# A change to a kernel

A Trainium2 kernel in Tile for eight cores. Each change is traced through the code before it is run; then its result is given, and at the end why.

## The inputs

From the reference program:

~~~python
D_MODEL = 1024
BATCH = 1
SEQ = 2048
DEPTH = 1
D_PLE = 256
GRID_W = 64
D_NA = D_MODEL // 2
NA_HEADS = 8
NA_HEAD_DIM = D_NA // NA_HEADS
NA_WIN_H = 8
NA_WIN_W = 16
NA_QBLOCK_W = 16
NA_KBLOCK_W = 32
NA_BIAS_H = 2 * NA_WIN_H - 1
NA_BIAS_W = 2 * NA_WIN_W - 1
D_ML = D_MODEL - D_NA
ML_HEADS = 4
ML_HEAD_DIM = D_ML // ML_HEADS
ML_CONV = 5
ML_CHUNK = 128
N_GATES = 4 * ML_HEADS
D_IN = 3 * D_NA + 4 * D_ML + N_GATES
D_MIX = D_NA + D_ML
N_GROUPS = 4
EXPERTS_PER_GROUP = 8
N_EXPERTS = N_GROUPS * EXPERTS_PER_GROUP
TOP_K = 2
D_EXPERT = 512
MOE_BLOCK = 128
EPS = 1e-6
NEG_INF = -1e30
kernel_name = 'hybrid_na2d_mlstm_hmoe_encoder'
_drawn_inputs = setup_float32
def setup_float32(seed: int = 0) -> dict:
    key = jax.random.key(0)
    ks = jax.random.split(key, 26)
    f32 = jnp.float32
    def nrm(k, shape, scale):
        return jax.random.normal(k, shape, f32) * scale
    def gain(k, shape):
        return 1.0 + nrm(k, shape, 0.02)
    f_bias = jnp.linspace(3.0, 6.0, ML_HEADS, dtype=f32)
    b_gate = jnp.concatenate([
        nrm(ks[2], (DEPTH, ML_HEADS), 0.1),
        f_bias + nrm(ks[3], (DEPTH, ML_HEADS), 0.1),
        nrm(ks[4], (DEPTH, ML_HEADS), 0.1),
        f_bias + nrm(ks[5], (DEPTH, ML_HEADS), 0.1)], axis=-1)
    return {
        'x': nrm(ks[0], (BATCH, SEQ, D_MODEL), 1.0),
        'p': nrm(ks[1], (DEPTH, BATCH, SEQ, D_PLE), 1.0),
        'w_in': nrm(ks[6], (DEPTH, D_MODEL, D_IN), D_MODEL ** -0.5),
        'b_gate': b_gate,
        'conv_w': nrm(ks[7], (DEPTH, ML_CONV, 2 * D_ML), ML_CONV ** -0.5),
        'conv_b': nrm(ks[8], (DEPTH, 2 * D_ML), 0.02),
        'rpb': nrm(ks[9], (DEPTH, NA_HEADS, NA_BIAS_H, NA_BIAS_W), 0.1),
        'g_na': gain(ks[10], (DEPTH, D_NA)),
        'g_ml': gain(ks[11], (DEPTH, D_ML)),
        'w_out': nrm(ks[12], (DEPTH, D_MIX, D_MODEL), D_MIX ** -0.5),
        'g_mix': gain(ks[13], (DEPTH, D_MODEL)),
        'g_moe': gain(ks[14], (DEPTH, D_MODEL)),
        'w_route_group': nrm(ks[15], (DEPTH, D_MODEL, N_GROUPS), D_MODEL ** -0.5),
        'b_route_group': nrm(ks[16], (DEPTH, N_GROUPS), 0.01),
        'w_route_expert': nrm(ks[17], (DEPTH, D_MODEL, N_EXPERTS), D_MODEL ** -0.5),
        'b_route_expert': nrm(ks[18], (DEPTH, N_EXPERTS), 0.01),
        'w_exp_gate': nrm(ks[19], (DEPTH, N_EXPERTS, D_MODEL, D_EXPERT), D_MODEL ** -0.5),
        'w_exp_up': nrm(ks[20], (DEPTH, N_EXPERTS, D_MODEL, D_EXPERT), D_MODEL ** -0.5),
        'w_exp_down': nrm(ks[21], (DEPTH, N_EXPERTS, D_EXPERT, D_MODEL), D_EXPERT ** -0.5),
        'g_ple': gain(ks[22], (DEPTH, D_MODEL)),
        'w_ple': nrm(ks[23], (DEPTH, D_PLE, D_MODEL), D_PLE ** -0.5),
        'w_ple_gate': nrm(ks[24], (DEPTH, D_MODEL, D_MODEL), D_MODEL ** -0.5),
        'g_final': gain(ks[25], (D_MODEL,)),
    }
def setup_float32(seed=0):
    import zlib
    import numpy as np
    out = dict(_drawn_inputs(seed))
    spreads = {}
    factors = {'conv_b': 5.146,
     'g_na': 8.677,
     'g_ml': 16.028,
     'b_route_group': 29.642,
     'b_route_expert': 15.853,
     'g_ple': 64.0,
     'g_final': 7.855,
     'g_moe': 4.965}
    for name, (base, spread) in spreads.items():
        noise = np.random.default_rng([zlib.crc32(name.encode()), seed]).standard_normal(out[name].shape)
        drawn = base * np.exp(spread * noise) if base else spread * noise
        out[name] = jnp.asarray(drawn.astype(out[name].dtype))
    for name, factor in factors.items():
        out[name] = (out[name] * factor).astype(out[name].dtype)
    return out
def setup_inputs():
    return {k: jnp.asarray(v).astype(jnp.bfloat16) for k, v in setup_float32(0).items()}
~~~

## The kernel

This version passes the check below. Parts that the changes do not touch are left out, as marked.

~~~python
import math
from contextlib import ExitStack
import numpy as np
import ml_dtypes
import concourse.bass as bass
from concourse import mybir
from concourse.masks import make_identity
from concourse.kernels.custom_comms.mesh import tile_mesh_allgather_device, tile_mesh_einops_device, MESH_ALLTOALL_FLAT_PATTERN
dt = mybir.dt
AF = mybir.ActivationFunctionType
OP = mybir.AluOpType
AX = mybir.AxisListType
BF, F16, F32, F32R, I32 = dt.bfloat16, dt.float16, dt.float32, dt.float32r, dt.int32
NPBF = ml_dtypes.bfloat16
GRP = [list(range(8))]
# ... lines 16 to 24 left out
def _np_consts():
# ... lines 26 to 29 left out
    for rt, R in enumerate((0, 8, 24)):
        for ct, j in enumerate((0, 1, 3)):
            kr0 = KR0[R // 8]
            for n in range(16):
                for l in range(32):
                    kr, kc = kr0 + n, KB[j] + l
                    r, cc = R + qr, 16 * j + qc
                    rs = np.clip(r - 4, 0, 24)
                    cs = np.clip(cc - 8, 0, 48)
# ... lines 39 to 48 left out
def kernel(tc, ins, outs, dbg=None):
    nc = tc.nc
    out = outs[0]
    consts = _np_consts()
    pid = nc.partition_id()
    head = pid // 2
# ... lines 55 to 67 stand in the diff
    utab = dram("utab", [23, 64], BF)
    es = ExitStack()
    with es:
        cst = es.enter_context(tc.tile_pool(name="cst", bufs=1))
        ps = es.enter_context(tc.psum_pool(name="ps", bufs=1))
        keep = es.enter_context(tc.tile_pool(name="keep", bufs=1))
        def big(d=F32, n=512):
            return ps.tile([128, n], d, name="pbig", tag="big", bufs=4)
        def ptr(d=BF, n=1024):
            return ps.tile([128, n], d, name="ptr", tag="tr", bufs=2)
        def psm(p, n, d=F32):
# ... lines 79 to 88 stand in the diff
        def load_x(j):
# ... lines 90 to 109 stand in the diff
        V.tensor_copy(idb[:], idf[:])
        idh = cst.tile([128, 128], F16, name="idh")
        V.tensor_copy(idh[:], idf[:])
        onesf = cst.tile([128, 128], F32, name="onesf")
        V.memset(onesf[:], 1.0)
        mhalf = cst.tile([128, 16], F32, name="mhalf")
        V.memset(mhalf[:], -0.5)
        iof = cst.tile([128, 128], F32, name="iof")
        G.iota(iof[:], pattern=[[1, 128]], base=0, channel_multiplier=0, allow_small_or_imprecise_dtypes=True)
        tokid = cst.tile([128, 16], F32, name="tokid")
        G.iota(tokid[:], pattern=[[128, 16]], base=1, channel_multiplier=1, allow_small_or_imprecise_dtypes=True)
        def rsqrt_mean(dst, src, n, cols):
# ... lines 122 to 186 stand in the diff
        for a in range(2):
            for k in range(5):
                G.tensor_scalar(cdg[:, a, k, :], idf[:], cw[:, a, k:k + 1], None, OP.mult)
        zq = Z.tile([128, 2, 2052], F32R, name="zq")
        V.memset(zq[:, :, 0:2].bitcast(F32), 0.0)
        V.memset(zq[:, :, 2050:2052].bitcast(F32), 0.0)
        def conv(blk):
            lo = blk * 512
            for a in range(2):
                pcv = big()
                for k in range(5):
                    T.matmul(pcv[:], cdg[:, a, k, :], zq[:, a, lo + k:lo + k + 512], start=k == 0, stop=k == 4)
                th2 = Z.tile([128, 512], F32, name="th2", tag="th2", bufs=2)
                S.activation(th2[:], pcv[:], AF.Tanh, scale=0.5, bias=cbh[:, a:a + 1])
                G.tensor_scalar(th2[:], th2[:], 1.0, None, OP.add)
                V.scalar_tensor_tensor((qml, kml)[a][:, lo:lo + 512], pcv[:], cw[:, a, 5:6], th2[:], OP.add, OP.mult)
# ... lines 203 to 206 left out
        def na_tables():
            nc.scalar.dma_start(bias[:], nc.inline_tensor(consts["namask"], name="namask").ap().rearrange("p (a n l) -> p a n l", a=9, n=16))
            zt = Z.tile([23, 64], BF, name="zt")
            V.memset(zt[:], 0.0)
            nc.sync.dma_start(utab, zt[:])
            nc.sync.dma_start(utab[4:19, 16:47], ins["rpb"][0][bass.ds(pid, 1)].rearrange("o a b -> (o a) b"))
            Ur = Z.tile([128, 768], BF, name="Ur")
            for qr in range(8):
                src = bass.AP(utab.tensor, utab.offset + qr * 64, [[1, 16], [64, 16], [1, 48]])
                (nc.sync if qr % 2 else nc.scalar).dma_start(Ur[qr * 16:(qr + 1) * 16].rearrange("p (n l) -> p n l", n=16), src)
            Jb = Z.tile([128, 128], BF, name="Jb")
            nc.sync.dma_start(Jb[:], nc.inline_tensor(consts["flip"], name="flip").ap())
            U = Z.tile([128, 16, 48], BF, name="U")
            for hf in range(2):
                pu = big()
                T.matmul(pu[:, 0:384], Jb[:], Ur[:, hf * 384:(hf + 1) * 384], start=True, stop=True)
                V.tensor_copy(U[:, hf * 8:hf * 8 + 8, :], pu[:, 0:384].rearrange("p (n l) -> p n l", n=8))
            for rt in range(3):
                for ct in range(3):
                    r0 = 4 if rt == 0 else 0
                    nr = 12 if rt != 1 else 16
                    c0 = (16, 8, 0)[ct]
                    bt = bias[:, rt * 3 + ct, 0:nr, :]
                    G.tensor_tensor(bt, bt, U[:, r0:r0 + nr, c0:c0 + 32], OP.add)
        def vtiles(blk):
            for g in (2 * blk, 2 * blk + 1):
                pt = psm(128, 256, F16)
                for j in range(4):
                    T.transpose(pt[:, j * 64:(j + 1) * 64], vB[:, g, j, :], idh[0:64, 0:64])
                S.copy(Vt[:, g, :, :], pt[:].rearrange("p (j d) -> p j d", j=4))
        kv = kT[:].rearrange("p (r c) -> p r c", c=64)
        def na_group(R8, j):
            nr, kr0 = NR[R8], KR0[R8]
            n = nr * 32
            rt = (0, 1, 1, 2)[R8]
            ct = (0, 1, 1, 2)[j]
            pS = big()
            T.matmul(pS[:, :n], idb[:], bias[:, rt * 3 + ct, 0:nr, :], start=True, stop=False)
# ... lines 245 to 251 stand in the diff
            V.reciprocal(rc[:], sm[:])
            pt = ptr(F16, 512)
# ... lines 254 to 260 stand in the diff
                T.matmul(po[:], PT[:, t * 128:(t + 1) * 128], Vt[:, kr0 // 4 + t, j, :], start=t == 0, stop=t == nk - 1)
            os_ = NA.tile([128, 64], F32, name="os_", tag="os_", bufs=3)
            S.activation(os_[:], po[:], AF.Copy, scale=rc[:, 0:1])
# ... lines 264 to 271 stand in the diff
                stats(xt[:], ms[:, j:j + 1])
                pt = ptr(BF, 1024)
                for k in range(8):
                    T.transpose(pt[:, k * 128:(k + 1) * 128], xt[:, k * 128:(k + 1) * 128], idb[:])
                dst = aT[:, :, jj * 128:(jj + 1) * 128]
                src = pt[:].rearrange("p (k t) -> p k t", k=8)
                if jj % 2:
                    S.copy(dst, src)
                else:
                    V.tensor_copy(dst, src)
                if j + 4 < 16:
                    load_x(j + 4)
            b4 = slice(blk * 4, blk * 4 + 4)
            rsqrt_mean(rs[:, b4], ms[:, b4], 1024, 4)
            prb = big()
            for jj in range(4):
                j = blk * 4 + jj
# ... lines 289 to 296 stand in the diff
                for k in range(8):
                    T.matmul(pz[:], wA[:, k, m * 128:(m + 1) * 128], aT[:, k, :], start=k == 0, stop=k == 7)
                if m == 0:
                    bl = "p (r j c) -> p j r c"
                    qb = qT[:, t0:t0 + 512].rearrange("p (j r c) -> p j r c", j=4, r=8)
                    for jb in range(4):
                        V.scalar_tensor_tensor(qb[:, jb], pz[0:64, :].rearrange(bl, r=8, j=4)[:, jb], 0.125, rb[0:64, :].rearrange(bl, r=8, j=4)[:, jb], OP.mult, OP.mult)
                    V.tensor_tensor(kT[:, t0:t0 + 512], pz[64:128, :], rb[64:128, :], OP.mult)
                elif m == 3:
                    V.tensor_tensor(vT[:, t0:t0 + 512], pz[:], rb[:], OP.mult)
                    vr = vT[0:64, t0:t0 + 512].rearrange("p (r c) -> p r c", c=64)
                    for jb in range(4):
# ... lines 309 to 355 stand in the diff
            for d in range(2):
                for a, t in enumerate((GI, GF)):
                    for hh in range(1):
# ... lines 359 to 379 stand in the diff
            V.tensor_tensor_scan(bb[F_, :], onesf[F_, :], lf[F_, :], 0.0, OP.mult, OP.add)
            V.tensor_tensor_scan(bb[R_, ::-1], onesf[R_, :], lf[R_, ::-1], 0.0, OP.mult, OP.add)
# ... lines 382 to 388 stand in the diff
            V.tensor_copy(tot[F_, 1:2], pm[F_, 127:128])
            V.tensor_copy(tot[R_, 1:2], pm[R_, 0:1])
# ... lines 391 to 402 stand in the diff
            V.tensor_tensor_scan(mnew[:, 0:16], mr[:, 0:16], gr[:, 0:16], 0.0, OP.max, OP.add)
            V.tensor_tensor_scan(mnew[:, 32:48][:, ::-1], mr[:, 32:48][:, ::-1], gr[:, 32:48][:, ::-1], 0.0, OP.max, OP.add)
            V.tensor_copy(R3[:, 0, 1:16], mnew[:, 0:15])
            V.tensor_copy(R3[:, 0, 32:47], mnew[:, 33:48])
            V.tensor_tensor(R3[:, 1, :], gr, mnew[:], OP.subtract)
# ... lines 408 to 421 stand in the diff
                T.transpose(pcol[:, a * 48:(a + 1) * 48], t[:], idf[0:48, 0:48])
            V.tensor_copy(col[:].rearrange("p a b -> p (a b)"), pcol[:])
            V.tensor_tensor(ww[:, 0, :], col[:, 0, :], bc[:, 1, :], OP.add)
            V.tensor_tensor(ww[:, 1, :], bc[:, 0, :], col[:, 2, :], OP.subtract)
            V.tensor_tensor(ww[:, 2, :], col[:, 1, :], col[:, 2, :], OP.add)
# ... lines 427 to 432 stand in the diff
                pt = psm(128, 256, F16)
                for c in range(4):
                    c16 = g * 4 + c
                    T.transpose(pt[:, c * 64:(c + 1) * 64], vT[64:128, c16 * 128:(c16 + 1) * 128], idh[64:128, 64:128])
                S.copy(Va[:, g * 4:g * 4 + 4, 0:64], pt[:].rearrange("p (j d) -> p j d", j=4))
                pt = ptr(F16, 512)
# ... lines 439 to 462 left out
            B2 = mix.enter_context(tc.tile_pool(name="B2", bufs=1))
            num = B2.tile([128, 2, 16, 65], F32, name="num")
# ... lines 465 to 498 left out
            for j in range(4):
                na_group(3, j)
            a2a(na_rcv.rearrange("a b c -> (a b c)"), na_snd.rearrange("a b c -> (a b c)"))
            for g in range(1, 4):
                ml_group(g)
            dn = B2.tile([128, 2, 16], F32, name="dn")
            S.activation(dn[:], num[:, :, :, 64], AF.Abs)
            V.tensor_tensor(dn[:], dn[:], ww[:, 2, :].rearrange("p (a b) -> p a b", a=3)[:, 0:3:2, :], OP.max)
# ... lines 507 to 515 stand in the diff
        D = dst_.enter_context(tc.tile_pool(name="D", bufs=1))
        def bcast(pool, name, ap, n):
            t = pool.tile([128, n], BF, name=name)
            nc.scalar.dma_start(t[:], ap.partition_broadcast(128))
# ... lines 520 to 543 left out
        for k in range(8):
            if k % 2:
                S.copy(w_out[:, k], w_ob[:, k])
            else:
                G.tensor_copy(w_out[:, k], w_ob[:, k])
# ... lines 549 to 556 stand in the diff
            S.activation(junk[:], src, AF.Square, accum_out=m[:])
            r = C.tile([128, 1], F32, name="rs_" + tag, tag="rs_" + tag, bufs=2)
            rsqrt_mean(r[:], m[:], 1024, 1)
            return r
# ... lines 561 to 567 stand in the diff
            S.activation(sq[:], yn[h][:], AF.Square)
            ss = D.tile([128, 8], F32, name="ss", tag="ss", bufs=2)
            V.tensor_reduce(ss[:], sq[:], axis=AX.X, op=OP.add)
            r8 = D.tile([128, 8], F32, name="r8", tag="r8", bufs=2)
            rsqrt_mean(r8[:], ss[:], 64, 8)
            V.tensor_tensor(yn[h][:], yn[h][:], r8[:].unsqueeze(2).to_broadcast([128, 8, 64]), OP.mult)
            G.tensor_tensor(yn[h][:].rearrange("p a b -> p (a b)"), yn[h][:].rearrange("p a b -> p (a b)"), g_na[:], OP.mult)
# ... lines 575 to 584 left out
        def project(h, src, k0):
            pt = ptr(F32, 512)
# ... lines 587 to 598 left out
        V.tensor_tensor(sig_o[:], sig_o[:], g_ml[:].unsqueeze(1).to_broadcast([128, 2, 512]), OP.mult)
        wrt = D.tile([128, 8, 36], F32, name="wrt")
        V.tensor_tensor(wrt[:], wrs[:], gm8[:].unsqueeze(2).to_broadcast([128, 8, 36]), OP.mult)
        jtab = C.tile([128, 2, 32], F32, name="jtab")
        gtab = C.tile([128, 32], F32, name="gtab")
# ... lines 604 to 609 stand in the diff
            project(h, ym[h], 4)
            for n in range(2):
                V.tensor_tensor(h1[:, h, n * 512:(n + 1) * 512], pz[h][n][:], own[:, h, n * 512:(n + 1) * 512], OP.add)
# ... lines 613 to 619 stand in the diff
                for k in range(4):
                    T.transpose(pt[:, k * 128:(k + 1) * 128], h1[:, h, (q * 4 + k) * 128:(q * 4 + k + 1) * 128], idf[:])
                S.copy(hT[:, q * 4:q * 4 + 4, :].rearrange("p k t -> p (k t)"), pt[:])
            pl = psm(128, 36)
            for k in range(8):
# ... lines 625 to 631 stand in the diff
        def sc(name, n=1):
            return C.tile([128, 2, n], F32, name=name)
        lgg, lge = lg[:, :, 0:4], lg[:, :, 4:36]
        lem = sc("lem", 32)
        gm = sc("gm")
        V.tensor_reduce(gm[:], lgg, axis=AX.X, op=OP.max)
        pen = sc("pen", 4)
        V.tensor_tensor(pen[:], lgg, gm[:].to_broadcast([128, 2, 4]), OP.is_equal)
        V.tensor_scalar(pen[:], pen[:], 1.0, BIG, OP.subtract, OP.mult)
        for h in range(2):
            V.tensor_tensor(lem[:, h].rearrange("p (a b) -> p a b", a=4), lge[:, h].rearrange("p (a b) -> p a b", a=4), pen[:, h].unsqueeze(2).to_broadcast([128, 4, 8]), OP.add)
# ... lines 643 to 659 stand in the diff
        V.tensor_tensor(eg[:], lgg, gm[:].to_broadcast([128, 2, 4]), OP.subtract)
        S.activation(eg[:], eg[:], AF.Exp)
        V.tensor_reduce(sg[:], eg[:], axis=AX.X, op=OP.add)
# ... lines 663 to 665 left out
        S.activation(ee[:], dd[:], AF.Exp)
# ... lines 667 to 678 left out
        C2 = es.enter_context(tc.tile_pool(name="C2", bufs=1))
        pp = C2.tile([128, 2, 1024], BF, name="pp")
        w_pg = C2.tile([128, 8, 1024], BF, name="w_pg")
        Mx = es.enter_context(ExitStack())
        M = Mx.enter_context(tc.tile_pool(name="M", bufs=1))
# ... lines 684 to 694 left out
        for h in range(2):
            pt = ptr(BF, 1024)
            for k in range(2):
                T.transpose(pt[:, k * 128:(k + 1) * 128], pin[:, h, k * 128:(k + 1) * 128], idb[:])
            pT = M.tile([128, 2, 128], BF, name="pT", tag="pT", bufs=2)
            S.copy(pT[:].rearrange("p k t -> p (k t)"), pt[:, 0:256])
            for n in range(2):
                pq = big()
# ... lines 703 to 714 stand in the diff
        pf = psm(128, 128)
        mkf = mk[:].rearrange("p g t -> p (g t)")
        T.matmul(pf[:, 0:64], trib[:], mkf, start=True, stop=True)
        T.matmul(pf[:, 64:128], oneb[:], mkf, start=True, stop=True)
        pft = M.tile([128, 2, 4, 16], F32, name="pft")
# ... lines 720 to 786 left out
        def moe_xt(X):
            XT = M.tile([128, 8, 128], BF, name="XT", tag="XT", bufs=3)
            pt = ptr(BF, 1024)
# ... lines 790 to 793 left out
        def moe_gu(XT, er):
# ... lines 795 to 800 left out
            hid = M.tile([128, 512], BF, name="hid", tag="hid", bufs=2)
            V.tensor_tensor(hid[:], pu_[:], sl[:], OP.mult)
            return hid
        def moe_ht(hid, n):
            pt2 = ptr(BF, 512)
            for k in range(4):
                T.transpose(pt2[:, k * 128:(k + 1) * 128], hid[:, k * 128:(k + 1) * 128], idb[:])
# ... lines 808 to 813 stand in the diff
                T.matmul(pq[:], hT_[:, k, :], Wd[:, bass.ds(er, 1), k, n * 512:(n + 1) * 512].rearrange("p o f -> p (o f)"), start=k == 0, stop=k == 3)
            Y = M.tile([128, 512], BF, name="Y", tag="Y", bufs=3)
            if i % 2:
# ... lines 817 to 823 stand in the diff
        XTs = [moe_xt(Xs[0])]
        hids, hTs = [], []
        for i in range(NT_STATIC):
            if i + 1 < NT_STATIC:
                XTs.append(moe_xt(Xs[i + 1]))
            if i + 3 < NT_STATIC:
                Xs.append(moe_in(ix[:, 0, i + 3:i + 4]))
# ... lines 831 to 849 left out
        Mx.close()
        E = es.enter_context(tc.tile_pool(name="E", bufs=1))
        for n in range(2):
            for h in range(2):
                for a in range(2):
                    Yg = E.tile([128, 512], BF, name="Yg", tag="Yg", bufs=4)
# ... lines 856 to 886 stand in the diff
~~~

## The check

Each version is built for the chip and then run in the instruction-level simulator with its race detector on. The run must end, and the outputs must be finite and agree with the reference within bounds. A version can fail by a data race, a semaphore race, a deadlock, NaN or inf, wrong values, a read of memory that it has not written, or a refusal by the build. The simulator fills memory that was never written with NaN and refuses most reads of bytes that still belong to an earlier tile. Tile gives a tile its slot at its first write; tiles of one tag take their slots in the order in which the code first writes them, while other ready work may be reordered; a deadlock over slots is found when the kernel is built.

## Change 1, to the kernel above

~~~diff
--- before.py
+++ after.py
@@ -55,13 +55,10 @@
     V, S, G, T = nc.vector, nc.scalar, nc.gpsimd, nc.tensor
     def dram(name, shape, d):
         return nc.dram_tensor(name, shape, d).ap()
-    gat_in = dram("gat_in", [16, 256], F32)
     gat_all = dram("gat_all", [8, 16, 256], F32)
     na_snd = dram("na_snd", [8, 256, 64], F32)
     na_rcv = dram("na_rcv", [8, 256, 64], F32)
-    ml_snd = dram("ml_snd", [8, 256, 64], F32)
-    ml_rcv = dram("ml_rcv", [8, 256, 64], F32)
-    t_snd = [dram("t_snd%d" % h, [128, 1024], BF) for h in range(2)]
+    ml_rcv = dram("ml_rcv", [8, 128, 128], F32)
     t_all = dram("t_all", [2, 1024, 1024], BF)
     e_buf = [dram("e_buf%d" % n, [2048, 512], BF) for n in range(2)]
     e_rcv = [dram("e_rcv%d" % n, [2048, 512], BF) for n in range(2)]
@@ -79,10 +76,18 @@
             return ps.tile([p, n], d, name="psm", tag="sm", bufs=2)
         def a2a(dst, src):
             tile_mesh_einops_device(tc, dst, src, rearrange=MESH_ALLTOALL_FLAT_PATTERN, replica_groups=GRP)
+        def share(dst, src, **how):
+            with tc.collective(replica_groups=GRP, shared_outs=[dst], sems=1) as cl:
+                (recv,) = cl.sems
+                n = cl.remote_dma_broadcast_einops(dst, src, remote_sem=recv, **how)
+                cl.wait_inc(recv, n, acquire=[dst])
         x_in, w_in = ins["x"][0], ins["w_in"][0]
         mix = es.enter_context(ExitStack())
         A = mix.enter_context(tc.tile_pool(name="A", bufs=1))
         NA = mix.enter_context(tc.tile_pool(name="NA", bufs=1))
+        GT = mix.enter_context(tc.tile_pool(name="GT", bufs=1))
+        ow = ExitStack()
+        OW = ow.enter_context(tc.tile_pool(name="OW", bufs=1, side="right"))
         zs = mix.enter_context(ExitStack())
         Z = zs.enter_context(tc.tile_pool(name="Z", bufs=1))
         xts = {}
@@ -90,20 +95,29 @@
             xts[j] = Z.tile([128, 1024], BF, name="xt", tag="xt", bufs=4)
             nc.sync.dma_start(xts[j][:], x_in[j * 128:(j + 1) * 128, :])
         load_x(0)
+        load_x(1)
         wr = w_in.rearrange("(k p) e -> p k e", p=128)
-        wst = Z.tile([128, 8, 528], BF, name="wst", tag="wst", bufs=1)
-        gst = cst.tile([128, 8], BF, name="gst")
-        nc.scalar.dma_start(gst[:], ins["g_mix"][0].rearrange("(k p) -> p k", p=128))
+        rows = cst.tile([20, 128], BF, name="rows")
+        nc.scalar.dma_start(rows[0:8], ins["g_mix"][0].rearrange("(k p) -> k p", p=128))
+        wst = OW.tile([128, 8, 512], BF, name="wst")
         for a, (c0, st, n) in enumerate(((0, 64, 64), (512, 64, 64), (1536, 0, 128), (2048, 0, 128), (1024, 64, 64), (2560, 64, 64))):
             o = (0, 64, 128, 256, 384, 448)[a]
             off = pid * 64 + c0 if st else head * 128 + c0
             eng = nc.sync if a % 2 else nc.scalar
             eng.dma_start(wst[:, :, o:o + n], wr[:, :, bass.ds(off, n)])
-        for j in range(1, 4):
+        for j in range(2, 4):
             load_x(j)
+        for a in range(2):
+            cs = slice(8 + 6 * a, 13 + 6 * a)
+            nc.scalar.dma_start(rows[cs], ins["conv_w"][0][:, bass.ds(head * 128 + 512 * a, 128)])
+            nc.scalar.dma_start(rows[13 + 6 * a:14 + 6 * a], ins["conv_b"][0][bass.ds(head * 128 + 512 * a, 128)].rearrange("(o c) -> o c", o=1))
         own = keep.tile([128, 2, 1024], BF, name="own")
         nc.scalar.dma_start(own[:], x_in[bass.ds(pid * 256, 256), :].rearrange("(a p) d -> p a d", p=128))
         sig_o = keep.tile([128, 2, 512], F32, name="sig_o")
+        bg16 = cst.tile([16, 1], BF, name="bg16")
+        nc.scalar.dma_start(bg16[:], ins["b_gate"][0].rearrange("(p o) -> p o", o=1))
+        wO = OW.tile([128, 8, 528], F32R, name="wO")
+        nc.gpsimd.dma_start(wO[:], wr[:, :, 3072:3600])
         idf = cst.tile([128, 128], F32, name="idf")
         make_identity(nc, idf[:])
         idb = cst.tile([128, 128], BF, name="idb")
@@ -122,65 +136,59 @@
             t = cst.tile([128, 16], F32, name="rsq_t", tag="rsq_t", bufs=4)
             V.tensor_scalar(t[:, :cols], src, 1.0 / n, EPS, OP.mult, OP.add)
             G.tensor_tensor(dst, t[:, :cols], mhalf[:, :cols], OP.pow)
-        gmix = cst.tile([128, 8], F32, name="gmix")
-        V.tensor_copy(gmix[:], gst[:])
+        cols = cst.tile([128, 20], F32, name="cols")
+        prw = psm(128, 20, BF)
+        T.transpose(prw[:], rows[:], idb[0:20, 0:20])
+        V.tensor_copy(cols[:], prw[:])
+        gmix = cols[:, 0:8]
+        cw = cols[:, 8:20].rearrange("p (a k) -> p a k", a=2)
+        gmb = OW.tile([128, 1024], BF, name="gmb")
+        nc.scalar.dma_start(gmb[:], ins["g_mix"][0].partition_broadcast(128))
         wA = Z.tile([128, 8, 512], F32R, name="wA")
         for k in range(8):
-            S.activation(wA[:, k, :], wst[:, k, 0:512], AF.Copy, scale=gmix[:, k:k + 1])
+            if k % 2:
+                V.tensor_scalar(wA[:, k, :], wst[:, k, :], gmix[:, k:k + 1], None, OP.mult)
+            else:
+                S.activation(wA[:, k, :], wst[:, k, :], AF.Copy, scale=gmix[:, k:k + 1])
         qT = A.tile([64, 2048], F32R, name="qT")
         kT = A.tile([64, 2048], F32R, name="kT")
         vT = A.tile([128, 2048], F16, name="vT")
         vB = Z.tile([64, 8, 4, 128], F16, name="vB")
         qml = A.tile([128, 2048], F16, name="qml")
         kml = A.tile([128, 2048], F16, name="kml")
-        wO = Z.tile([128, 8, 528], F32R, name="wO")
-        bg16 = cst.tile([16, 1], BF, name="bg16")
-        nc.scalar.dma_start(bg16[:], ins["b_gate"][0].rearrange("(p o) -> p o", o=1))
         bg = cst.tile([16, 1], F32, name="bg")
         V.tensor_copy(bg[:], bg16[:])
         def stats(xt, ms):
             junk = Z.tile([128, 1024], BF, name="junk", tag="junk", bufs=1)
             S.activation(junk[:], xt, AF.Square, accum_out=ms)
-        def own_prep():
-            wov = Z.tile([128, 8, 528], BF, name="wov", tag="wst", bufs=1)
-            nc.scalar.dma_start(wov[:], wr[:, :, 3072:3600])
-            for k in range(8):
-                G.tensor_scalar(wO[:, k, :], wov[:, k, :], gmix[:, k:k + 1], None, OP.mult)
         def own_phase():
-            oms = Z.tile([128, 2], F32, name="oms")
-            ors = Z.tile([128, 2], F32, name="ors")
+            oms = OW.tile([128, 2], F32, name="oms")
+            ors = OW.tile([128, 2], F32, name="ors")
             for h in range(2):
                 stats(own[:, h, :], oms[:, h:h + 1])
             rsqrt_mean(ors[:], oms[:], 1024, 2)
-            ownT = Z.tile([128, 8, 256], F32R, name="ownT")
+            ownT = OW.tile([128, 8, 256], F32R, name="ownT")
             for h in range(2):
-                xs = Z.tile([128, 1024], F32, name="xs", tag="xs", bufs=1)
-                V.tensor_scalar(xs[:], own[:, h, :], ors[:, h:h + 1], None, OP.mult)
                 for q in range(2):
+                    xs = OW.tile([128, 512], F32, name="xs", tag="xs", bufs=1)
+                    V.scalar_tensor_tensor(xs[:], own[:, h, q * 512:(q + 1) * 512], ors[:, h:h + 1], gmb[:, q * 512:(q + 1) * 512], OP.mult, OP.mult)
                     pt = ptr(F32, 512)
                     for k in range(4):
-                        T.transpose(pt[:, k * 128:(k + 1) * 128], xs[:, (q * 4 + k) * 128:(q * 4 + k + 1) * 128], idf[:])
+                        T.transpose(pt[:, k * 128:(k + 1) * 128], xs[:, k * 128:(k + 1) * 128], idf[:])
                     V.tensor_copy(ownT[:, q * 4:q * 4 + 4, h * 128:(h + 1) * 128], pt[:].rearrange("p (k t) -> p k t", k=4))
             pg = psm(16, 256)
             for k in range(8):
                 T.matmul(pg[:], wO[:, k, 512:528], ownT[:, k, :], start=k == 0, stop=k == 7)
-            gsb = Z.tile([16, 256], F32, name="gsb")
+            gsb = OW.tile([16, 256], F32, name="gsb")
             V.tensor_scalar(gsb[:], pg[:], bg[:, 0:1], None, OP.add)
-            nc.sync.dma_start(gat_in, gsb[:])
-            tile_mesh_allgather_device(tc, gat_all, gat_in, replica_groups=GRP)
+            share(gat_all, gsb[:], repeat="R p f -> S R p f")
             for h in range(2):
                 po = big()
                 for k in range(8):
                     T.matmul(po[:], ownT[:, k, h * 128:(h + 1) * 128], wO[:, k, 0:512], start=k == 0, stop=k == 7)
-                th = Z.tile([128, 512], F32, name="th", tag="th2", bufs=2)
+                th = OW.tile([128, 512], F32, name="th", tag="th", bufs=1)
                 S.activation(th[:], po[:], AF.Tanh, scale=0.5)
                 V.tensor_scalar(sig_o[:, h, :], th[:], 0.5, 0.5, OP.mult, OP.add)
-        cw16 = Z.tile([128, 2, 6], BF, name="cw16")
-        for a in range(2):
-            nc.scalar.dma_start(cw16[:, a, 0:5], ins["conv_w"][0][:, bass.ds(head * 128 + 512 * a, 128)].rearrange("k c -> c k"))
-            nc.scalar.dma_start(cw16[:, a, 5:6], ins["conv_b"][0][bass.ds(head * 128 + 512 * a, 128)].rearrange("(c o) -> c o", o=1))
-        cw = Z.tile([128, 2, 6], F32, name="cw")
-        V.tensor_copy(cw[:], cw16[:])
         cbh = Z.tile([128, 2], F32, name="cbh")
         V.tensor_scalar(cbh[:], cw[:, :, 5], 0.5, None, OP.mult)
         cdg = Z.tile([128, 2, 5, 128], F32R, name="cdg")
@@ -245,7 +253,7 @@
             T.matmul(pS[:, :n], qT[:, (R8 * 4 + j) * 128:(R8 * 4 + j + 1) * 128], kv[:, kr0:kr0 + nr, KB[j]:KB[j] + 32], start=False, stop=True)
             nm = NA.tile([128, 1], F32, name="nm", tag="nm", bufs=4)
             V.tensor_reduce(nm[:], pS[:, :n], axis=AX.X, op=OP.max, negate=True)
-            P = NA.tile([128, 512], F16, name="P", tag="P", bufs=3)
+            P = NA.tile([128, 512], F16, name="P", tag="P", bufs=2)
             sm = NA.tile([128, 1], F32, name="sm", tag="smr", bufs=4)
             S.activation(P[:, :n], pS[:, :n], AF.Exp, bias=nm[:, 0:1], accum_out=sm[:, 0:1])
             rc = NA.tile([128, 1], F32, name="rc", tag="rcr", bufs=4)
@@ -254,7 +262,7 @@
             nk = n // 128
             for t in range(nk):
                 T.transpose(pt[:, t * 128:(t + 1) * 128], P[:, t * 128:(t + 1) * 128], idh[:])
-            PT = NA.tile([128, 512], F16, name="PT", tag="PT", bufs=3)
+            PT = NA.tile([128, 512], F16, name="PT", tag="PT", bufs=2)
             V.tensor_copy(PT[:, :n], pt[:, :n])
             po = psm(128, 64)
             for t in range(nk):
@@ -264,8 +272,9 @@
             for hf in range(2):
                 dst = na_snd[R8 * 2 + hf].rearrange("(r c) f -> r c f", c=64)[:, j * 16:j * 16 + 16, :]
                 (nc.sync if hf and R8 < 2 else nc.scalar).dma_start(dst, os_[hf * 64:hf * 64 + 64, :])
-        def zblk(blk):
-            aT = Z.tile([128, 8, 512], F32R, name="aT", tag="aT", bufs=2)
+        aTs, rbs = {}, {}
+        def zprep(blk):
+            aT = aTs[blk] = Z.tile([128, 8, 512], F32R, name="aT", tag="aT", bufs=2)
             for jj in range(4):
                 j = blk * 4 + jj
                 xt = xts[j]
@@ -289,8 +298,10 @@
                 dg = Z.tile([128, 128], F32, name="dg", tag="dg", bufs=2)
                 V.tensor_scalar(dg[:], idf[:], rs[:, j:j + 1], None, OP.mult)
                 T.matmul(prb[:, jj * 128:(jj + 1) * 128], onesf[:], dg[:], start=True, stop=True)
-            rb = Z.tile([128, 512], F32, name="rb", tag="rb", bufs=2)
+            rb = rbs[blk] = Z.tile([128, 512], F32, name="rb", tag="rb", bufs=2)
             S.copy(rb[:], prb[:])
+        def zmm(blk):
+            aT, rb = aTs[blk], rbs[blk]
             t0 = blk * 512
             for m in range(4):
                 pz = big()
@@ -309,47 +320,13 @@
                         G.tensor_copy(vB[:, blk * 2:blk * 2 + 2, jb, :].rearrange("p g (r c) -> p g r c", c=32), vr.rearrange("p (g r) c -> p g r c", r=4)[:, :, :, KB[jb]:KB[jb] + 32])
                 else:
                     V.tensor_tensor(zq[:, m - 1, 2 + t0:2 + t0 + 512], pz[:], rb[:], OP.mult)
-        zblk(0)
-        own_prep()
-        na_tables()
-        zblk(1)
-        own_phase()
-        vtiles(0)
-        vtiles(1)
-        for j in range(4):
-            na_group(0, j)
-        conv(0)
-        zblk(2)
-        vtiles(2)
-        for j in range(4):
-            na_group(1, j)
-        conv(1)
-        zblk(3)
-        vtiles(3)
-        conv(2)
-        conv(3)
-        zs.close()
-        P1 = es.enter_context(tc.tile_pool(name="P1", bufs=1, side="right"))
-        Wg = P1.tile([128, 4, 8, 512], BF, name="Wg")
-        Wu = P1.tile([128, 4, 8, 512], BF, name="Wu")
-        Wd = P1.tile([128, 4, 4, 1024], BF, name="Wd")
-        def load_expert(g):
-            for t, n in ((Wg, "w_exp_gate"), (Wu, "w_exp_up"), (Wd, "w_exp_down")):
-                nc.sync.dma_start(t[:, g], ins[n][0][bass.ds(pid + 8 * g, 1)].rearrange("o (k p) f -> p (o k) f", p=128))
-        B = mix.enter_context(tc.tile_pool(name="B", bufs=1))
-        if True:
-            mlm = B.tile([128, 1024], BF, name="mlm")
-            col = B.tile([128, 3, 48], F32, name="col")
-            ww = B.tile([128, 4, 48], F32, name="ww")
-            mub = B.tile([48, 128], BF, name="mub")
-            Va = B.tile([128, 16, 65], F16, name="Va")
-            Cp = B.tile([128, 2, 17, 65], F16, name="Cp")
-            us = ExitStack()
-            U_ = us.enter_context(tc.tile_pool(name="U_", bufs=1))
-            zz = U_.tile([128, 512], BF, name="zz")
-            V.memset(zz[:], 0.0)
-            GI = U_.tile([48, 128], F32, name="GI")
-            GF = U_.tile([48, 128], F32, name="GF")
+        mlm = GT.tile([128, 1024], BF, name="mlm")
+        col = GT.tile([128, 3, 48], F32, name="col")
+        ww = GT.tile([128, 4, 48], F32, name="ww")
+        mub = GT.tile([48, 128], BF, name="mub")
+        def ml_gates():
+            GI = GT.tile([48, 128], F32, name="GI")
+            GF = GT.tile([48, 128], F32, name="GF")
             V.memset(GI[:], 0.0)
             V.memset(GF[:], 0.0)
             gv = gat_all.rearrange("r g (h l) -> r g h l", h=2)
@@ -359,21 +336,15 @@
                         src = gv[:, bass.ds(head + (2 * d + a) * 4, 1), :, :].rearrange("r o h l -> (r o) h l")
                         nc.sync.dma_start(t[32 * d:32 * d + 16, :], src)
             nc.scalar.dma_start(mlm[:], nc.inline_tensor(consts["mlmask"], name="mlmask").ap())
-            for g in range(2):
-                load_expert(g)
-            for n in range(2):
-                nc.sync.dma_start(e_buf[n].rearrange("(a p) f -> p a f", p=128), zz[:].unsqueeze(1).to_broadcast([128, 16, 512]))
-            for g in range(2, 4):
-                load_expert(g)
-            e1 = U_.tile([48, 128], F32, name="e1")
+            e1 = GT.tile([48, 128], F32, name="e1")
             S.activation(e1[:], GF[:], AF.Abs)
             S.activation(e1[:], e1[:], AF.Exp, scale=-1.0)
             S.activation(e1[:], e1[:], AF.Ln, bias=1.0)
-            lf = U_.tile([48, 128], F32, name="lf")
+            lf = GT.tile([48, 128], F32, name="lf")
             V.scalar_tensor_tensor(lf[:], GF[:], 0.0, e1[:], OP.min, OP.subtract)
-            bb = U_.tile([48, 128], F32, name="bb")
-            cc = U_.tile([48, 128], F32, name="cc")
-            pm = U_.tile([48, 128], F32, name="pm")
+            bb = GT.tile([48, 128], F32, name="bb")
+            cc = GT.tile([48, 128], F32, name="cc")
+            pm = GT.tile([48, 128], F32, name="pm")
             V.memset(bb[:], 0.0)
             V.memset(pm[:], 0.0)
             F_, R_ = slice(0, 16), slice(32, 48)
@@ -382,7 +353,7 @@
             V.tensor_tensor(cc[:], GI[:], bb[:], OP.subtract)
             V.tensor_tensor_scan(pm[F_, :], cc[F_, :], cc[F_, :], -3e38, OP.max, OP.max)
             V.tensor_tensor_scan(pm[R_, ::-1], cc[R_, ::-1], cc[R_, ::-1], -3e38, OP.max, OP.max)
-            tot = U_.tile([48, 2], F32, name="tot")
+            tot = GT.tile([48, 2], F32, name="tot")
             V.memset(tot[:], 0.0)
             V.tensor_copy(tot[F_, 0:1], bb[F_, 127:128])
             V.tensor_copy(tot[R_, 0:1], bb[R_, 0:1])
@@ -391,12 +362,12 @@
             prow = psm(1, 96)
             T.matmul(prow[:, 0:48], tot[:, 0:1], idf[0:48, 0:48], start=True, stop=True)
             T.matmul(prow[:, 48:96], tot[:, 1:2], idf[0:48, 0:48], start=True, stop=True)
-            row = U_.tile([1, 96], F32, name="row")
+            row = GT.tile([1, 96], F32, name="row")
             V.tensor_copy(row[:], prow[:])
             gr, mr = row[:, 0:48], row[:, 48:96]
-            mrow = U_.tile([1, 49], F32, name="mrow")
-            mnew = U_.tile([1, 48], F32, name="mnew")
-            R3 = U_.tile([1, 3, 48], F32, name="R3")
+            mrow = GT.tile([1, 49], F32, name="mrow")
+            mnew = GT.tile([1, 48], F32, name="mnew")
+            R3 = GT.tile([1, 3, 48], F32, name="R3")
             V.memset(mrow[:], 0.0)
             V.memset(mnew[:], 0.0)
             V.memset(R3[:], 0.0)
@@ -408,14 +379,14 @@
             V.tensor_tensor(R3[:, 2, :], R3[:, 1, :], R3[:, 0, :], OP.add)
             pbc = psm(128, 144)
             T.matmul(pbc[:], onesf[0:1, :], R3[:].rearrange("p a b -> p (a b)"), start=True, stop=True)
-            bc = U_.tile([128, 3, 48], F32, name="bc")
+            bc = GT.tile([128, 3, 48], F32, name="bc")
             V.tensor_copy(bc[:].rearrange("p a b -> p (a b)"), pbc[:])
             pmc = psm(48, 1)
             T.matmul(pmc[:], R3[:, 0, :], onesf[0:1, 0:1], start=True, stop=True)
-            mcol = U_.tile([48, 1], F32, name="mcol")
+            mcol = GT.tile([48, 1], F32, name="mcol")
             V.tensor_copy(mcol[:], pmc[:])
             V.tensor_scalar(mub[:], pm[:], mcol[:, 0:1], None, OP.max)
-            muf = U_.tile([48, 128], F32, name="muf")
+            muf = GT.tile([48, 128], F32, name="muf")
             V.tensor_copy(muf[:], mub[:])
             pcol = psm(128, 144)
             for a, t in enumerate((cc, bb, muf)):
@@ -427,6 +398,52 @@
             V.tensor_scalar(ww[:, 2, :], ww[:, 2, :], -1.0, math.log(4.0 * math.sqrt(128.0)), OP.mult, OP.add)
             V.tensor_copy(ww[:, 3, :], bc[:, 2, :])
             S.activation(ww[:].rearrange("p a b -> p (a b)"), ww[:].rearrange("p a b -> p (a b)"), AF.Exp)
+        zz = cst.tile([128, 512], BF, name="zz")
+        G.memset(zz[:], 0.0)
+        def load_w(t, n):
+            for g in range(4):
+                nc.sync.dma_start(t[:, g], ins[n][0][bass.ds(pid + 8 * g, 1)].rearrange("o (k p) f -> p (o k) f", p=128))
+        zprep(0)
+        zprep(1)
+        zmm(0)
+        own_phase()
+        ow.close()
+        P1 = es.enter_context(tc.tile_pool(name="P1", bufs=1, side="right"))
+        Wg = P1.tile([128, 4, 8, 512], BF, name="Wg")
+        na_tables()
+        zprep(2)
+        zmm(1)
+        load_w(Wg, "w_exp_gate")
+        ml_gates()
+        vtiles(0)
+        vtiles(1)
+        for j in range(4):
+            na_group(0, j)
+        conv(0)
+        zprep(3)
+        zmm(2)
+        for n in range(2):
+            nc.sync.dma_start(e_buf[n].rearrange("(a p) f -> p a f", p=128), zz[:].unsqueeze(1).to_broadcast([128, 16, 512]))
+        vtiles(2)
+        for j in range(4):
+            na_group(1, j)
+        conv(1)
+        zmm(3)
+        vtiles(3)
+        conv(2)
+        conv(3)
+        zs.close()
+        P2 = es.enter_context(tc.tile_pool(name="P2", bufs=1, side="right"))
+        Wu = P2.tile([128, 4, 8, 512], BF, name="Wu")
+        Wd = P2.tile([128, 4, 4, 1024], BF, name="Wd")
+        load_w(Wu, "w_exp_up")
+        load_w(Wd, "w_exp_down")
+        B = mix.enter_context(tc.tile_pool(name="B", bufs=1))
+        if True:
+            Va = B.tile([128, 16, 65], F16, name="Va")
+            Cp = B.tile([128, 2, 17, 65], F16, name="Cp")
+            us = ExitStack()
+            U_ = us.enter_context(tc.tile_pool(name="U_", bufs=1))
             V.memset(Va[:, :, 64:65], 1.0)
             kt = U_.tile([128, 16, 128], F16, name="kt")
             for g in range(4):
@@ -507,9 +524,9 @@
             V.reciprocal(dn[:], dn[:])
             for d in range(2):
                 (V, G)[d].tensor_tensor(num[:, d, :, 0:64], num[:, d, :, 0:64], dn[:, d].unsqueeze(2).to_broadcast([128, 16, 64]), OP.mult)
-            V.tensor_tensor(num[:, 0, :, 0:64], num[:, 0, :, 0:64], num[:, 1, :, 0:64], OP.add)
-            nc.scalar.dma_start(ml_snd.rearrange("r (h p) f -> p (r h) f", p=128), num[:, 0, :, 0:64])
-            a2a(ml_rcv.rearrange("a b c -> (a b c)"), ml_snd.rearrange("a b c -> (a b c)"))
+            hm = B2.tile([128, 8, 128], F32, name="hm")
+            V.tensor_tensor(hm[:].rearrange("p r (h f) -> p (r h) f", h=2), num[:, 0, :, 0:64], num[:, 1, :, 0:64], OP.add)
+            share(ml_rcv, hm[:], rearrange="R p S f -> S R p f")
         mix.close()
         C = es.enter_context(tc.tile_pool(name="C", bufs=1))
         dst_ = es.enter_context(ExitStack())
@@ -549,8 +566,6 @@
         h1 = C.tile([128, 2, 1024], F32, name="h1")
         w12 = C.tile([128, 2, 2], F32, name="w12")
         gix = C.tile([128, 2, 2], I32, name="gix")
-        code_snd = dram("code_snd", [8, 2, 128], F32)
-        code_rcv = dram("code_rcv", [8, 2, 128], F32)
         def token_ms(src, tag):
             m = C.tile([128, 1], F32, name="ms_" + tag, tag="ms_" + tag, bufs=2)
             junk = C.tile([128, 1024], BF, name="junkc", tag="junkc", bufs=1)
@@ -561,7 +576,7 @@
         ym, pz, yT = [], [], []
         for h in range(2):
             t = D.tile([128, 8, 64], F32, name="ym", tag="ym", bufs=2)
-            nc.scalar.dma_start(t[:], ml_rcv[:, h * 128:(h + 1) * 128, :].rearrange("r p f -> p r f"))
+            nc.scalar.dma_start(t[:], ml_rcv[:, :, h * 64:(h + 1) * 64].rearrange("r p f -> p r f"))
             ym.append(t)
         def norm_na(h):
             sq = D.tile([128, 8, 64], F32, name="sq", tag="sq", bufs=2)
@@ -604,6 +619,7 @@
         for h in range(2):
             G.iota(jtab[:, h], pattern=[[0, 4], [256, 8]], base=h * 128, channel_multiplier=1, allow_small_or_imprecise_dtypes=True)
         G.iota(gtab[:], pattern=[[1, 4], [0, 8]], base=1, channel_multiplier=0, allow_small_or_imprecise_dtypes=True)
+        tbs_ = []
         lg = C.tile([128, 2, 36], F32, name="lg")
         for h in range(2):
             norm_ml(h)
@@ -613,7 +629,7 @@
             r1 = token_ms(h1[:, h, :], "h1")
             tb_ = D.tile([128, 1024], BF, name="tb_", tag="tb_", bufs=2)
             V.scalar_tensor_tensor(tb_[:], h1[:, h, :], r1[:, 0:1], g_moe[:], OP.mult, OP.mult)
-            nc.sync.dma_start(t_snd[h], tb_[:])
+            tbs_.append(tb_)
             hT = D.tile([128, 8, 128], F32, name="hT", tag="hT", bufs=2)
             for q in range(2):
                 pt = ptr(F32, 512)
@@ -625,7 +641,7 @@
                 T.matmul(pl[:], hT[:, k, :], wrt[:, k, :], start=k == 0, stop=k == 7)
             V.scalar_tensor_tensor(lg[:, h, :], pl[:], r1[:, 0:1], brt[:], OP.mult, OP.add)
             if h == 0:
-                tile_mesh_allgather_device(tc, t_all[0], t_snd[0], replica_groups=GRP)
+                share(t_all[0].rearrange("(r p) f -> r p f", r=8), tb_[:], repeat="R p f -> S R p f")
         if dbg == "h1":
             nc.sync.dma_start(out.rearrange("(h p) f -> p h f", p=128), h1[:])
             return
@@ -643,17 +659,13 @@
         t8 = sc("t8", 8)
         sel = sc("sel", 32)
         cd = sc("cd", 8)
-        cT = C.tile([8, 2, 128], F32, name="cT")
-        pc = psm(8, 256)
+        cda = C.tile([128, 8, 16], F32, name="cda")
         for h in range(2):
             V.max(t8[:, h], lem[:, h])
             V.scalar_tensor_tensor(sel[:, h], lem[:, h], t8[:, h, 1:2], gtab[:], OP.is_ge, OP.mult)
             V.tensor_reduce(cd[:, h], sel[:, h].rearrange("p (g c) -> p c g", g=4), axis=AX.X, op=OP.add)
-            T.transpose(pc[:, h * 128:(h + 1) * 128], cd[:, h], idf[:])
-        V.tensor_copy(cT[:].rearrange("p a b -> p (a b)"), pc[:])
-        nc.sync.dma_start(code_snd, cT[:])
-        a2a(code_rcv.rearrange("a b c -> (a b c)"), code_snd.rearrange("a b c -> (a b c)"))
-        tile_mesh_allgather_device(tc, t_all[1], t_snd[1], replica_groups=GRP)
+        share(cda[:], cd[:].rearrange("p h c -> p (h c)"), repeat="R p f -> S p R f")
+        share(t_all[1].rearrange("(r p) f -> r p f", r=8), tbs_[1][:], repeat="R p f -> S R p f")
         eg = sc("eg", 4)
         sg = sc("sg")
         dd = sc("dd")
@@ -703,12 +715,8 @@
                 for k in range(2):
                     T.matmul(pq[:], pT[:, k, :], w_pl[:, k, n * 512:(n + 1) * 512], start=k == 0, stop=k == 1)
                 S.copy(pp[:, h, n * 512:(n + 1) * 512], pq[:])
-        ctr = M.tile([16, 128], F32, name="ctr")
-        nc.sync.dma_start(ctr[:], code_rcv.rearrange("r h p -> (r h) p"))
-        pcd = psm(128, 16)
-        T.transpose(pcd[:], ctr[:], idf[0:16, 0:16])
         code = M.tile([128, 16], F32, name="code")
-        V.tensor_copy(code[:], pcd[:])
+        V.tensor_copy(code[:].unsqueeze(2), cda[:].rearrange("p r (h c) -> p (r h) c", c=8)[:, :, bass.ds(pid, 1)])
         mk = M.tile([128, 4, 16], BF, name="mk")
         for g in range(4):
             V.tensor_scalar(mk[:, g, :], code[:], float(g + 1), None, OP.is_equal)
@@ -808,6 +816,7 @@
             hT_ = M.tile([128, 4, 128], BF, name="hT_", tag="hT%d" % n)
             S.copy(hT_[:].rearrange("p k t -> p (k t)"), pt2[:, 0:512])
             return hT_
+        scat = [[], []]
         def moe_down(hT_, er, n, si, i):
             pq = big()
             for k in range(4):
@@ -817,7 +826,10 @@
                 S.copy(Y[:], pq[:])
             else:
                 V.tensor_copy(Y[:], pq[:])
-            G.indirect_dma_start(out=e_buf[n], out_offset=bass.IndirectOffsetOnAxis(ap=si, axis=0), in_=Y[:], in_offset=None, bounds_check=2047, oob_is_err=False)
+            w = G.indirect_dma_start(out=e_buf[n], out_offset=bass.IndirectOffsetOnAxis(ap=si, axis=0), in_=Y[:], in_offset=None, bounds_check=2047, oob_is_err=False)
+            for o in scat[n]:
+                tc.declare_no_dep(w.ins, o.ins, reason="slots hold distinct tokens")
+            scat[n].append(w)
         def er_of(ap):
             return T.value_load(ap, min_val=0, max_val=3)
         Xs = [moe_in(ix[:, 0, i:i + 1]) for i in range(3)]
@@ -856,31 +868,31 @@
                     G.indirect_dma_start(out=Yg[:], out_offset=None, in_=e_rcv[n], in_offset=bass.IndirectOffsetOnAxis(ap=gix[:, h, a:a + 1], axis=0))
                     hn = h1[:, h, n * 512:(n + 1) * 512]
                     V.scalar_tensor_tensor(hn, Yg[:], w12[:, h, a:a + 1], hn, OP.mult, OP.add)
+        rTs = []
         for h in range(2):
             h2 = h1[:, h, :]
             r2 = token_ms(h2, "h2")
-            rb_ = E.tile([128, 1024], BF, name="rb_", tag="rb_", bufs=1)
+            rb_ = E.tile([128, 1024], BF, name="rb_", tag="rb_", bufs=2)
             V.scalar_tensor_tensor(rb_[:], h2, r2[:, 0:1], g_ple[:], OP.mult, OP.mult)
-            rT = E.tile([128, 8, 128], BF, name="rT", tag="rT", bufs=1)
+            rT = E.tile([128, 8, 128], BF, name="rT", tag="rT", bufs=2)
             pt = ptr(BF, 1024)
             for k in range(8):
                 T.transpose(pt[:, k * 128:(k + 1) * 128], rb_[:, k * 128:(k + 1) * 128], idb[:])
             S.copy(rT[:].rearrange("p k t -> p (k t)"), pt[:])
+            rTs.append(rT)
+        for h in range(2):
+            h2 = h1[:, h, :]
             for n in range(2):
                 pq = big()
                 for k in range(8):
-                    T.matmul(pq[:], rT[:, k, :], w_pg[:, k, n * 512:(n + 1) * 512], start=k == 0, stop=k == 7)
+                    T.matmul(pq[:], rTs[h][:, k, :], w_pg[:, k, n * 512:(n + 1) * 512], start=k == 0, stop=k == 7)
                 sgm = E.tile([128, 512], F32, name="sgm", tag="sgm", bufs=2)
                 S.activation(sgm[:], pq[:], AF.Tanh, scale=0.5)
-                G.tensor_scalar(sgm[:], sgm[:], 0.5, 0.5, OP.mult, OP.add)
-                V.tensor_tensor(sgm[:], sgm[:], pp[:, h, n * 512:(n + 1) * 512], OP.mult)
-                V.tensor_tensor(h2[:, n * 512:(n + 1) * 512], h2[:, n * 512:(n + 1) * 512], sgm[:], OP.add)
+                V.scalar_tensor_tensor(sgm[:], sgm[:], 1.0, pp[:, h, n * 512:(n + 1) * 512], OP.add, OP.mult)
+                V.scalar_tensor_tensor(h2[:, n * 512:(n + 1) * 512], sgm[:], 0.5, h2[:, n * 512:(n + 1) * 512], OP.mult, OP.add)
             r3 = token_ms(h2, "h3")
             ob = E.tile([128, 1024], BF, name="ob", tag="ob", bufs=2)
             V.scalar_tensor_tensor(ob[:], h2, r3[:, 0:1], g_fin[:], OP.mult, OP.mult)
             every = E.tile([128, 8, 1024], BF, name="every%d" % h)
-            with tc.collective(replica_groups=GRP, shared_outs=[every[:]], sems=1) as cl:
-                (recv,) = cl.sems
-                cl.remote_dma_broadcast_einops(every[:], ob[:], remote_sem=recv, repeat="R p f -> S p R f")
-                cl.wait_inc(recv, 16, acquire=[every[:]])
+            share(every[:], ob[:], repeat="R p f -> S p R f")
             nc.sync.dma_start(out[0].rearrange("(r h p) f -> p h r f", h=2, p=128)[:, h], every[:])
~~~

### Trace

1. The hunks in order.
 - DRAM names: `gat_in`, `ml_snd`, `t_snd` go; `ml_rcv` becomes [8,128,128].
 - `share`, a collective with one semaphore; new pools GT and OW (right side).
 - `rows` [20,128] replaces `gst` and `cw16`; `wO` comes by a gpsimd DMA.
 - `cols` by PE transpose; `gmb`; half of the `wA` scaling goes to V.
 - `own_phase` moves to OW. P and PT go from 3 to 2 buffers.
 - `zblk` splits into `zprep` and `zmm`; the gate block becomes `ml_gates`; weight loads are split over P1 and P2.
 - `hm` is sent by `share`; `ym` reads with a new index.
 - `tb_` is sent straight from SBUF; `cda` replaces the code exchange; `declare_no_dep` goes between scatters; the tail runs in two passes.

2. Rows and columns. `rows[0:8]` holds g_mix. For a=0, `cs` is 8:13 (conv_w, five taps) and row 13 is conv_b. For a=1 it is 14:19 and row 19. All 20 rows are written. `T.transpose(prw[:], rows[:], idb[0:20, 0:20])` gives [128,20] BF in PSUM, even in count and packed. `cols[:, 8:20]` as (a k), a=2, gives cw[:,0,0:5] taps and cw[:,0,5] bias. `idb` is written before this use. Only DMAs start at partitions 8, 13, 14 and 19, so no compute operand starts off a quadrant.

3. `wO` and the gain. `nc.gpsimd.dma_start(wO[:], ...)` casts BF to F32R; the Trainium skill's DMA page allows a casting DMA only from GpSimd, and this is GpSimd. `wO` no longer carries g_mix, so `xs` must. `xs = own * ors * gmb`, with `gmb` indexed by feature q*512..., supplies it. Each q makes a [128,512] xs, and the transposes index it by k*128 with k up to 3, ending at 512. Both SBUF tensors start at partition 0. The gate columns 512:528 come from the same product, so the gain reaches them too.

4. Do the slots of `zprep`/`zmm` cycle? aT has 2 slots: zprep(0) slot 0, zprep(1) slot 1, zmm(0) reads slot 0, zprep(2) takes slot 0 after it. zmm(1) precedes zprep(3), which takes slot 1; zmm(2), zmm(3) follow. rb has the same order. xt has 4 slots: zprep(0) loads 4..7 as 0..3 are consumed. No later reader holds a slot that an earlier first write needs.

5. Are readers after producers? na_group(0) needs key rows 0..11, and zmm(1) gives rows up to 15. na_group(1) reads at most 16 rows from KR0[1]; clipping from row 8 puts the first at 4, so 4..19, and zmm(2) gives up to 23. vtiles(0..2) precede likewise. conv(0) reads zq columns up to 515, token 513, in block 1. conv(1) reads to token 1025, block 2, after zmm(2). conv(2) and conv(3) follow zmm(3). `na_tables()` precedes group 0.

6. The gates. `share(gat_all, gsb[:], repeat="R p f -> S R p f")` fills [R,16,256], the layout that `gv` reads. `ml_gates` is called after `own_phase`. mlm, col, ww and mub are made outside the function, so later readers find them. Whether left-out lines 439 to 498 use a name now local to `ml_gates` cannot be seen.

7. Space at the fullest time, Z with OW, in bytes.
 - Z: xt 8192, wA 16384, vB 8192, junk 2048, cdg 5120, zq 16416, th2 4096, aT 32768, rb 4096, dg 1024, tables 3456, ms and rs 128, cbh 32: 101952.
 - A: 28672, plus bias 9216 and Vt 4096 if those unseen tiles are there: 41984.
 - NA about 5248; GT about 9760; keep 8192; cst about 3872.
 - OW: 8192+16896+2048+8192+2048+1024+2048+64 = 40512.
 The sum is 211520 against about 212,800. It is tight but below, and the unseen lines leave doubt. Once OW closes, Wg needs 32768 in place of 40512. With P2 open, Z's 101952 is gone and 65536 comes in. The tail's E pool gains 4096 after M closed, and its rough total stays near 203000.

8. Pool nesting. OW is opened on the right, closed, then P1 and P2 stack there. Z closes before B opens on the left. Wg's loads wait for OW's tiles, and `own_phase` depends on nothing behind those loads. No circle appears. `own_phase` uses `junk` from Z, still open.

9. The mLSTM exchange. num chunk index r*2+h, viewed `p (r h) f`, lands in hm[p, r, h*64+f]. "R p S f -> S R p f" sends slice S to core S at ml_rcv[R,p,:]. The reader takes `ml_rcv[:, :, h*64:(h+1)*64]` as p r f, which is source R's 64 features for token h*128+p. The order equals the old `[:, h*128:(h+1)*128, :]`.

10. The code exchange. cd is [128, h, c], sent as 16 columns; cda[p, R, h*8+c]. `"p r (h c) -> p (r h) c"` has r step 16 and h step 8, so it merges with step 8. The slice `bass.ds(pid, 1)` picks c = pid, giving code[p, r*2+h]. That matches the old ctr transposed. Values 0..4 stay fp32. `wait_inc(..., acquire=[dst])` stands before the V copy. cda has no other writer.

11. `share`'s count. The old form waited for 16 after one broadcast; the new one waits for the `n` the call returns. If n is the number of arrivals the call causes, it fits both the broadcast and the rearrange. The Trainium skill does not say what it returns. Its naming and use are consistent. Sources gsb, tb_ and hm are tiles whose release covers their accessors; no slot is refilled in the two-deep tb_ tag. t_all[0] and t_all[1] are disjoint halves.

12. Scatters. `tc.declare_no_dep(w.ins, o.ins, ...)` drops order between writes into one `e_buf[n]`. Can two hit one row? Each token picks one group, and its experts in that group have different c, hence different cores; a core sees a token at most once. Real rows are distinct, and padding is presumably dropped by `bounds_check=2047`, though how ix pads is left out. The DMA page's accumulate warning does not bear, since these are plain writes of separate rows. The zero fill and the later all-to-all are different pairs, not named in the declaration. Whether the tracker keeps each of them against every scatter is builder behaviour that is not shown.

13. The tail. (tanh+1)*pp, then *0.5 + h2, equals (0.5 tanh+0.5)*pp + h2. rT with 2 buffers keeps both halves alive for the second loop; rb_ likewise. PSUM tags are unchanged, 4+2+2 banks. pq in PSUM is read by S only.

14. Weighing. No printed line yields a fault. The riskiest new access is the unordered scatter into `e_buf`, closed by the routing's distinct tokens and `bounds_check`. Second comes the narrow space sum, then the returned count. The forecast is a pass, with doubt left on those three.

Verdict before the run: it passes the check (chance of passing: 70 in 100).

### Result

The version passed the check.

## Why change 1 passed

A near version produced NaN or inf:

~~~text
concourse.bass_interp.WorkerFailure: Worker process crashed during simulation: 1 (exit code 1), 2 (exit code 1), 3 (exit code 1), 4 (exit code 1), 5 (exit code 1), 6 (exit code 1), 7 (exit code 1), 8 (exit code 1)
Worker 1 raised bass_rust.NonfiniteError: psm_171 has 256 nan elements, 9.090909090909092%
(The other workers' errors are in this exception's `raised`, and on stderr.)
~~~

From that version to this one:

~~~diff
--- before.py
+++ after.py
@@ -98,5 +98,5 @@
         load_x(1)
         wr = w_in.rearrange("(k p) e -> p k e", p=128)
-        rows = cst.tile([22, 128], BF, name="rows")
+        rows = cst.tile([20, 128], BF, name="rows")
         nc.scalar.dma_start(rows[0:8], ins["g_mix"][0].rearrange("(k p) -> k p", p=128))
         wst = OW.tile([128, 8, 512], BF, name="wst")
@@ -137,7 +137,7 @@
             V.tensor_scalar(t[:, :cols], src, 1.0 / n, EPS, OP.mult, OP.add)
             G.tensor_tensor(dst, t[:, :cols], mhalf[:, :cols], OP.pow)
-        cols = cst.tile([128, 22], F32, name="cols")
-        prw = psm(128, 22, BF)
-        T.transpose(prw[:], rows[:], idb[0:22, 0:22])
+        cols = cst.tile([128, 20], F32, name="cols")
+        prw = psm(128, 20, BF)
+        T.transpose(prw[:], rows[:], idb[0:20, 0:20])
         V.tensor_copy(cols[:], prw[:])
         gmix = cols[:, 0:8]
~~~

The closest break is the packed parameter tile. `rows` is declared `[20, 128]` and filled only by DMAs: `rows[0:8]` by g_mix, rows 8 to 12 and 14 to 18 through `cs = slice(8 + 6 * a, 13 + 6 * a)`, and rows 13 and 19 by conv_b. That is 8 + 2 × (5 + 1) = 20 rows, so `T.transpose(prw[:], rows[:], idb[0:20, 0:20])` reads no unwritten row.

The near version declared 22 rows and transposed with `idb[0:22, 0:22]`, while the fill lines were the same. Rows 20 and 21 had no writer and held the simulator's NaN. In the [128, 22] output they become two columns: 2 × 128 = 256 NaN of 2816 elements, 9.0909 %, exactly the message for `psm_171`. The copy into `cols` takes all 22 columns, and later code uses only `cols[:, 0:8]` and `cols[:, 8:20]`, but the run already stopped at the PSUM tile.

The deciding rule comes from the check's description and the message: memory never written is NaN, and here the non-finite PSUM result ended the run. The size 20 in `rows`, `prw`, `cols` and the identity slice prevents it.

On a chip. No chip run of this version is shown, and a pass in the simulator leaves that open.

The trace in hindsight. Step 2 decided this risk: "All 20 rows are written" holds on a recount, though step 14 ranked the scatter as riskiest instead. One false remark is in step 13: after saying that rT stays alive for the second loop it adds "rb_ likewise", but `rb_` is read only by the transposes of the first loop; the second reads `rTs[h]`. The space sum of step 7 recounts to 211520 against about 212,800. Steps 6, 7, 11 and 12 rested on left-out lines or builder behaviour. The pass settles, for the simulator, that the tiles fit, that no name is missing, that the count returned to `share` serves its wait, and that the scatters, whose mutual order `declare_no_dep` drops, raise no race.

To carry over. When small parameter loads are packed as rows of one tile and turned by a PE transpose, count the rows that the DMAs write and compare that with the tile's partition count and the identity slice, since in the simulator a row of memory that was never written becomes a whole NaN column in PSUM, and a copy of the whole PSUM tile reads it even if later code does not use it.
